# A change to a kernel

A Trainium2 kernel in raw Bass. Each change is traced through the code before it is run; then its result is given, and at the end why.

## The inputs

From the reference program:

~~~python
D_MODEL = 1024
BATCH = 1
SEQ = 512
DEPTH = 2
N_MIXERS = 2
PLE_DIM = 256
ATT_HEADS = 16
ATT_HEAD_DIM = 64
ATT_WIDTH = ATT_HEADS * ATT_HEAD_DIM
QUERY_BLOCK = 128
REC_HEADS = 8
REC_KEY_DIM = 128
REC_VAL_DIM = 128
REC_WIDTH = REC_HEADS * REC_KEY_DIM
REC_VWIDTH = REC_HEADS * REC_VAL_DIM
CHUNK = 64
N_ATT_LAYERS = (DEPTH + 1) // 2
N_REC_LAYERS = DEPTH // 2
EPS = 1e-6
DEPTH_2 = 1
HEAD_DIM = 64
N_HEADS_A = 8
N_HEADS_B = 8
WIDTH_A = N_HEADS_A * HEAD_DIM
WIDTH_B = N_HEADS_B * HEAD_DIM
ROPE_DIM = HEAD_DIM // 4
ROPE_THETA = 500000.0
IDX_HEADS = 8
IDX_DIM = 64
TOPK_MAX = 256
BLOCK_Q = 128
D_FF = 4 * D_MODEL
IN_SPLITS = (WIDTH_A, WIDTH_A, WIDTH_A,
             WIDTH_B, WIDTH_B, WIDTH_B,
             IDX_HEADS * IDX_DIM, IDX_DIM,
             IDX_HEADS,
             D_MODEL, D_MODEL)
IN_COLS = sum(IN_SPLITS)
_drawn_inputs = setup_inputs
def setup_inputs(seed=0):
    out = dict(first_inputs(seed))
    for name, value in second_inputs(seed + 1).items():
        if name != "x":
            out[name + "_2"] = value
    return out
def setup_inputs(seed=0):
    import zlib
    import numpy as np
    out = dict(_drawn_inputs(seed))
    spreads = {}
    factors = {'b_ada_2': 4.807, 'g_post_mix_2': 3.677, 'g_pre_ffn_2': 3.712, 'g_post_ffn_2': 3.82}
    for name, (base, spread) in spreads.items():
        noise = np.random.default_rng([zlib.crc32(name.encode()), seed]).standard_normal(out[name].shape)
        drawn = base * np.exp(spread * noise) if base else spread * noise
        out[name] = __import__('jax').numpy.asarray(drawn.astype(out[name].dtype))
    for name, factor in factors.items():
        out[name] = (out[name] * factor).astype(out[name].dtype)
    return out
~~~

## The kernel

This version passes the check below. Parts that the changes do not touch are left out, as marked.

~~~python
from contextlib import ExitStack
import numpy as np
import concourse.bass as bass
from concourse import mybir
P = 128
T = 512
TT = T // P
D = 1024
KT = D // P
G = 512
HD = 64
NEG = -3.0e38
EPS = 1e-6
TOPK = min(256, T // 4)
ISCALE = (64 ** -0.5) * (8 ** -0.5)
STK_UNIT = [(0, 0), (1, 0), (2, 0), (2, 256)]
STK_COLS = [512, 384, 384]
GATE_A = [3, 7, 0, 4, 1, 5, 2, 6]
GATE_B = [3, 7, 0, 4, 1, 5, 2, 6]
# ... lines 20 to 25 stand in the diff
ALU = mybir.AluOpType
ACT = mybir.ActivationFunctionType
AX = mybir.AxisListType
TV = "DDDDAADDADDAA"
TV_T, TV_V, TV_G = (0, 2, 6, 9), (5, 8, 11, 12), 4
MID = "AAAADDDDAAAADDDD"
MID_T = (4, 6, 12, 14)
def out_stages(l, extra):
    return [(f"outa{l}", "DDDD", 2, 0, 0), (f"pt{l}", "DD", 0, 0, 0), *extra, (f"outb{l}", "DDDD", 2, 0, 0),
            (f"mid{l}", MID, 2, 0, 0), (f"pg{l}", "A" * 7, 4, 8, 0)]
STAGES = [
    ("tv0", "AAAA", 2, 0, 0), ("v0", "AAAA", 2, 0, 0), ("fl0", "A", 0, 0, 0), ("q0", "A" * 8, 4, 0, 0), ("ka0", "AAAA", 2, 0, 0),
    ("ada_r", "A", 0, 0, 0), ("kb0", "AAAA", 2, 0, 0), ("ada_c", "A", 0, 0, 0), ("g0", "", 4, 0, 0),
    *out_stages(0, []),
    ("tv1", TV, 2, 0, 0), ("v1", "AAAA", 2, 0, 0), ("fq1", "A" * 16, 8, 8, 0), ("ada_l", "D", 0, 0, 0), ("g1", "", 4, 0, 0),
    *out_stages(1, [("modt", "A", 0, 0, 0)]),
    ("tv2", TV, 2, 0, 0), ("qi2", "AAAAAAADDDAA", 2, 4, 0), ("vb2", "AAAAAAA" * 4, 2, 0, 0), ("qka2", "A" * 16, 4, 8, 0),
    ("b2", "A" * 8, 4, 0, 0), ("ga2", "", 4, 0, 0), ("gb2", "", 4, 0, 0), ("merge2", "A" * 16, 4, 16, 8),
    ("outa2", "DDDD", 2, 0, 0), ("outb2", "DDDD", 2, 0, 0), ("norm3", "D" * 8 + "AAAA", 2, 4, 4),
    ("ffn", "AAAADDDDDDDD" * 7 + "D" * 8, 30, 28, 28),
# ... lines 46 to 65 left out
    def after(self, ins):
        self.mark(ins)
        self.wait()
def build(nc, a):
    ctx = ExitStack()
    with ctx:
# ... lines 72 to 77 left out
        slots = sb("slots", [P, 4 * 4096])
        at = {x: slots_at + 4 * 4096 * j for j, x in enumerate("ABCD")}
        slot = {x: slots[:, 4096 * j:4096 * j + 4096] for j, x in enumerate("ABCD")}
        feat = {x: slot[x][:, :].rearrange("p (k t) -> p k t", k=KT) for x in "ABCD"}
        tok = {x: slot[x][:, :].rearrange("p (t d) -> p t d", t=TT) for x in "ABCD"}
        xh, xl = sb("xh", [P, KT, T], F32R), sb("xl", [P, KT, T], F32R)
        y_at = nc.sbuf_base
        yh = sb("yh", [P, KT, T], F32R)
        yl_at = nc.sbuf_base
        yl = sb("yl", [P, KT, T], F32R)
        wk = nc.alloc_sbuf_tensor_at("work_hi", [P, KT, T], F32, offset=y_at)
        wl = nc.alloc_sbuf_tensor_at("work_lo", [P, KT, T], F32, offset=yl_at)
# ... lines 90 to 101 left out
        grow = sb("gain_row", [P, D])
        mask_at = nc.sbuf_base
        mask = sb("causal_mask", [P, T])
        stick = nc.alloc_sbuf_tensor_at("stick_sums", [P, 2 * P], F32R, offset=grow_at)
# ... lines 106 to 110 left out
        small = sb("small_columns", [P, P + KT])
        gain0 = small[:, P:P + KT]
# ... lines 113 to 117 left out
        lbc = sb("lb_cols", [P, 6, KT])
# ... lines 119 to 123 left out
        perm = slot["D"][:, 3072:3200]
        rope = [slot["D"][:, 2048:2560], slot["D"][:, 2560:3072]]
        dup, perm_dup = slot["D"][:, 3200:3328], slot["D"][:, 3328:3456]
        wki = slot["B"][:, 2 * D:3 * D].rearrange("p (k n) -> p k n", k=KT)
        wki_h = nc.alloc_sbuf_tensor_at("w_ki_hi", [P, KT, P], F32R, offset=at["B"] + 12288)
        wki_l = nc.alloc_sbuf_tensor_at("w_ki_lo", [P, KT, P], F32R, offset=at["B"] + 8192)
# ... lines 130 to 136 left out
        tok_p = slot["C"][:, 0:1024].rearrange("p (t d) -> p t d", t=TT)
        junk = [slot["C"][:, 2048 + D * j:3072 + D * j] for j in range(2)]
        mod_rows = slot["C"][0:48, 1024:1152]
        p_h = nc.alloc_sbuf_tensor_at("p_hi", [P, 2, T], F32R, offset=at["D"])
        p_l = nc.alloc_sbuf_tensor_at("p_lo", [P, 2, T], F32R, offset=at["D"] + 4096)
        g_row, s_row = slot["B"][:, 0:D], slot["B"][:, D:2 * D]
        g_row3, s_row3 = slot["A"][:, 0:D], slot["A"][:, D:2 * D]
        wfl = slot["B"][:, 3 * D:4 * D].rearrange("p (k n) -> p k n", k=KT)
        wfl_h = nc.alloc_sbuf_tensor_at("w_fl_hi", [P, KT, P], F32R, offset=at["B"] + 4096)
        wfl_l = nc.alloc_sbuf_tensor_at("w_fl_lo", [P, KT, P], F32R, offset=at["B"] + 8192)
        tri, ones = stick[:, 0:P], stick[:, P:2 * P]
        strict, strict_neg = grow[:, 2 * P:3 * P], grow[:, 3 * P:4 * P]
        stk_sp = [[feat["A"][:, 3 * e + u, :] for u in range(3)] for e in range(2)]
        stk_at = [[feat["A"][:, 6, :], feat["A"][:, 7, :], slot["C"][:, 0:G]],
                  [slot["C"][:, j * D:j * D + G] for j in (1, 2, 3)]]
        stk_hi = [[ev_r[:, 0, :], ev_r[:, 1, :], mask_r[:, :]], [grow_r[:, :], yh[:, 7, :], yl[:, 7, :]]]
        stk_lo = [[stick_lo[:, 3 * e + u, :] for u in range(3)] for e in range(2)]
        isc = slot["A"][:, 2048:3328]
# ... lines 155 to 157 left out
            return wk[:, 6 + tile, :] if tile < 2 else feat["A"][:, tile - 2, :]
# ... lines 159 to 167 left out
        top_s = [[ev[:, e, :], ev[:, 2 + e, :], wl[:, 4 + e, :]] for e in range(2)]
# ... lines 169 to 178 left out
        S = {}
        def sg(name):
            if name not in S:
                S[name] = sem(name)
            return S[name]
        def emptied(n):
            return free[WHO[n]], WHO[:n + 1].count(WHO[n])
# ... lines 186 to 197 left out
        def _(sp):
# ... lines 199 to 212 left out
            def load_beside(w, c0):
                for t in range(4):
                    s = slot_of()
                    sp.dma_start(beside_r[s], cols(w, c0 + t * 256, 256, kn=KT)).then_inc(w_landed[s], 16)
# ... lines 217 to 293 left out
        def _(pe):
            def wait_bank(n):
                if n >= 8:
                    pe.wait_ge(*emptied(n - 8))
# ... lines 298 to 310 left out
            def group(n, c, feature_major, act_h=xh, act_l=xl, a0=0, chunks=2, kn=4, ready=None, tile_ready=None, between=None):
                for ch in range(chunks):
                    pe.wait_ge(w_ready, c + (ch - 1))
                    for m in range(4):
                        if ch == 0:
                            wait_bank(n + m)
                            if tile_ready:
                                pe.wait_ge(*tile_ready(m))
# ... lines 319 to 331 left out
            def group_by_halves(n, c, act_h, act_l, tile_ready=None, last=None, ahead_of_last=None):
                for half in range(2):
                    for ch in range(2):
                        if half == 0:
                            pe.wait_ge(w_ready, c + (ch - 1))
                        for m in (2 * half, 2 * half + 1):
                            at_bank = last if last is not None and m == 3 else n + m
                            if ch == 1 and m == 3 and ahead_of_last:
                                ahead_of_last()
                            if ch == 0:
                                wait_bank(at_bank)
                                if tile_ready:
                                    pe.wait_ge(*tile_ready(m))
# ... lines 345 to 351 left out
            def groups(name, count, kinds, skip=0, **kw):
                n0, c0 = BASE[name][0] + 4 * skip, BASE[name][1] + 2 * skip
                for g in range(count):
                    group(n0 + 4 * g, c0 + 2 * g, kinds, **kw)
# ... lines 356 to 366 left out
            def norm_and_values(name, ready):
# ... lines 368 to 374 left out
                for ch in range(2):
                    for m in range(2):
                        if m == 0:
                            pe.wait_ge(w_ready, c + (ch - 1))
                        if ch == 0:
                            pe.wait_ge(*emptied(n0 + TV_T[m] + 1))
# ... lines 381 to 390 left out
                for m in range(2, 4):
                    pe.wait_ge(*emptied(n0 + TV_T[m] + 1))
# ... lines 393 to 398 left out
            def beside(x, tile, k):
                c = BASE[x][1] + tile // 2
                cut = slice(tile % 2 * P, tile % 2 * P + P)
                if k == 0:
                    pe.wait_ge(sg(x + "_free"), tile + 1)
                    pe.wait_ge(w_ready, c - 1)
                w_h, w_l = beside_h[c % SLOTS][:, k, cut], beside_l[c % SLOTS][:, k, cut]
                pe.matmul(ps[:, 7, :], w_h, xh[:, k, :], start=k == 0, stop=False)
                pe.matmul(ps[:, 7, :], w_h, xl[:, k, :], start=False, stop=False)
                mm = pe.matmul(ps[:, 7, :], w_l, xh[:, k, :], start=False, stop=k == 7)
                if k == 7:
                    mm.then_inc(sg(x + "_full"), 1)
                    if tile % 2:
                        pe.drain().then_inc(w_free, 1)
            def all_banks_free(name):
                for n in range(BASE[name][0] - 8, BASE[name][0]):
                    pe.wait_ge(*emptied(n))
            def attention(x, pairs, bias, side, probs, turned, q_of, k_of, v_of):
                steps, per = 4 * pairs, pairs // 2
                for t in range(steps + 3):
                    if t < steps:
                        i, q = divmod(t, 4)
                        kw = (q + 1) * P
                        banks = [ps[:, 2 * e + t % 2, 0:kw] for e in range(2)]
                        if t >= 2:
                            pe.wait_ge(sg(x + "_max"), 2 * (t - 1))
                        for e in range(2):
                            hs = slice(HD * e, HD * e + HD)
                            mm = pe.matmul(banks[e], q_of(i)[hs, q * P:q * P + P], k_of(i)[hs, 0:kw], start=True, stop=not bias)
                            if not bias:
                                mm.then_inc(sg(x + "_scores"), 1)
                        if bias:
                            for e in range(2):
                                hs = slice(HD * e, HD * e + HD)
                                pe.matmul(banks[e], sel_neg[hs, 2 * i + e:2 * i + e + 1].broadcast_to([HD, P]), bias_k[hs, 0:kw],
                                          start=False, stop=True).then_inc(sg(x + "_scores"), 1)
                    if 2 <= t < steps + 2:
                        b = t - 2
                        for e in range(2):
                            pe.wait_ge(sg(x + "_norm"), 2 * b + (e + 1))
                            if b >= 1:
                                pe.wait_ge(sg(x + "_evac"), 2 * b + e - 1)
                            for j in range(b % 4 + 1):
                                mm = pe.transpose(ps[:, 4 + e, j * P:j * P + P], probs[e][b % 3][:, j * P:j * P + P], ident[:, :])
                            mm.then_inc(sg(x + "_turned"), 1)
                    if t >= 3:
                        b = t - 3
                        i, q = divmod(b, 4)
                        if q == 0 and i >= 1:
                            pe.wait_ge(sg(x + "_out"), i)
                        pe.wait_ge(sg(x + "_evac"), 2 * b + 2)
                        for j in range(q + 1):
                            for e in range(2):
# ... lines 452 to 462 stand in the diff
                pe.wait_ge(sg("v_lo"), k + 1)
                for m in range(TT):
                    mm = three(bank(n0 + m), k // 4, k % 4, xh, xl, k, m, False, k == 0, k == KT - 1)
                    if k == KT - 1:
                        mm.then_inc(bank_full, 1)
                if k == 3:
                    mm.then_inc(w_free, 1)
            pe.drain().then_inc(w_free, 1)
            def row_of_roots(ch, m):
                if ch == 0 and m == 0:
                    pe.wait_ge(const_in, 16)
                    pe.wait_ge(*emptied(n0))
                    for t in range(TT):
                        mm = pe.matmul(ps[:, 0, t * P:t * P + P], stat[:, 32 + t:33 + t].broadcast_to([P, P]), ident[:, :], start=True, stop=True)
                    mm.then_inc(sg("row_full"), 1)
            groups("v0", 1, False, between=row_of_roots)
            n = BASE["fl0"][0]
            pe.wait_ge(sg("fl_split"), 1)
            wait_bank(n)
            for k in range(KT):
# ... lines 483 to 486 left out
                mm = pe.matmul(bank(n), wfl_l[:, k, :], xh[:, k, :], start=False, stop=k == KT - 1)
# ... lines 488 to 492 left out
                if ch == 0 and m == 3:
                    pe.wait_ge(sg("ada_acc"), 8)
                    wait_bank(n)
                    for g in range(2):
                        for q in range(4):
                            mm = pe.matmul(bank(n)[32 * q:32 * q + 32, :], one_in_32[:, 2 - g:34 - g], ada_acc[4 * g + q],
                                           start=g == 0, stop=g == 1)
                    mm.then_inc(bank_full, 1)
            groups("kb0", 1, True, between=modulation_rows)
            n = BASE["ada_c"][0]
            pe.wait_ge(*emptied(BASE["ada_r"][0]))
            wait_bank(n)
            picks = ident[:, :].rearrange("p (q r) -> p r q", q=4)
            for c in range(4):
                mm = pe.matmul(bank(n)[:, 8 * c:8 * c + 8], ada_rows[:, c * P:c * P + P], picks[:, 0:2, :], start=True, stop=True)
            mm.then_inc(bank_full, 1)
            all_banks_free("outa0")
            pe.wait_ge(sg("fox_bias"), 1)
            attention("fox", 8, True, "g0", fox_s, fox_p, lambda i: feat["A"][:, i, :], lambda i: feat["B"][:, i, :],
# ... lines 512 to 518 stand in the diff
                    wait_bank(n + k)
                    for t in range(TT):
                        tr = pe.transpose(bank(n + k)[:, t * P:t * P + P], tok_p[:, t, k * P:k * P + P], ident[:, :])
                    tr.then_inc(bank_full, 1)
                if l == 1:
                    n = BASE["modt"][0]
                    wait_bank(n)
                    pe.wait_ge(sg("mod_ready"), 1)
                    pe.transpose(bank(n)[:, 0:P], small[:, 0:P], ident[:, :]).then_inc(bank_full, 1)
                groups(f"outb{l}", 1, False, act_h=yh, act_l=yl)
                n0, c0, _, _ = BASE[f"mid{l}"]
                pe.wait_ge(*emptied(BASE[f"pt{l}"][0] + 1))
                for half in range(2):
                    group(n0 + 8 * half, c0 + half, False, act_h=p_h, act_l=p_l, chunks=1, kn=2)
                    for t in (2 * half, 2 * half + 1):
                        turn(n0 + MID_T[t], t, h, (sg(f"post{l}"), t + 1))
                groups(f"pg{l}", 1, False, tile_ready=lambda m: emptied(n0 + MID_T[m] + 1))
                group_by_halves(BASE[f"pg{l}"][0] + 4, BASE[f"pg{l}"][1] + 2, xh, xl, last=gate_bank(l, 7),
                                ahead_of_last=lambda: first_turns(f"tv{l + 1}", sg(f"tv{l + 1}_xn")))
            def turn_output(i, e, b):
# ... lines 539 to 564 left out
            pe.sem_inc(bank_full, 1)
            all_banks_free("outa1")
            pe.sem_inc(sg("rec_full"), 2)
            pe.wait_ge(sg("f_ready"), KT)
            pe.wait_ge(sg("r_cleared"), 1)
            for i in range(4):
                q_, k_ = [feat["A"][:, 2 * i + e, :] for e in range(2)], [feat["C"][:, 2 * i + e, :] for e in range(2)]
                for s in range(8):
                    for e in range(2):
# ... lines 574 to 587 left out
                        for unit in [u] if u < 8 else [] if u == 8 else [u - 1] if u < 15 else []:
                            beside("g1", 2 * i + unit // 8, unit % 8)
# ... lines 590 to 600 left out
                for unit in (14, 15):
                    beside("g1", 2 * i + unit // 8, unit % 8)
# ... lines 603 to 624 left out
            def permuted(n, m, matrix, src):
                pe.wait_ge(*emptied(m))
# ... lines 627 to 636 left out
            for k in range(KT):
                pe.matmul(bank(n + 4), wki_h[:, k, :], xh[:, k, :], start=k == 0, stop=False)
                pe.matmul(bank(n + 4), wki_h[:, k, :], xl[:, k, :], start=False, stop=False)
                mm = pe.matmul(bank(n + 4), wki_l[:, k, :], xh[:, k, :], start=False, stop=k == KT - 1)
# ... lines 641 to 653 left out
            for m in range(TT):
# ... lines 655 to 667 left out
                for q in range(1, TT):
                    kw = (q + 1) * P
                    for e in range(2):
                        wait_bank(n + 2 * q + e - 1)
                    for e in range(2):
                        hs = slice(HD * e, HD * e + HD)
                        pe.matmul(bank(n + 2 * q + e - 1)[:, 0:kw], feat["A"][hs, m, q * P:q * P + P], ki_raw[hs, 0:kw],
# ... lines 675 to 683 left out
            attention("top", 4, False, "ga2", top_s, top_p, lambda i: feat["B"][:, i, :], lambda i: feat["B"][:, 4 + i, :],
# ... lines 685 to 695 left out
            def stick_first(i, u):
                if i > 0:
                    pe.wait_ge(sg("stk_att"), stk(i - 1, 1, u))
                for j in [j for j in reversed(range(TT)) if STK_UNIT[j][0] == u]:
                    stick_scores(i, j, True)
            def stick_sums(i, j):
                pe.wait_ge(sg("stk_sp"), stk(i, 1, STK_UNIT[j][0]))
                stick_scores(i, j, False)
                for e in range(2):
                    for j2 in range(j, TT):
                        u, o = STK_UNIT[j2]
                        cut = slice(o, o + (TT - j2) * P)
                        pe.matmul(unit_bank(e, j, j2), tri if j2 == j else ones, stk_hi[e][u][:, cut], start=False, stop=False)
                        mm = pe.matmul(unit_bank(e, j, j2), tri if j2 == j else ones, stk_lo[e][u][:, cut], start=False, stop=j2 == TT - 1)
                    if j < 3:
                        mm.then_inc(sg("stk_r"), 1)
            def stick_beside(i, units):
                for unit in units:
                    beside("gb2", 2 * i + unit // 8, unit % 8)
# ... lines 715 to 720 stand in the diff
                stick_sums(i, 2)
                stick_beside(i, range(10, 11))
                stick_sums(i, 1)
                stick_beside(i, range(11, 12))
                stick_sums(i, 0)
                stick_beside(i, range(12, 14))
                if i < 3:
                    stick_first(i + 1, 2)
                    stick_first(i + 1, 1)
                stick_beside(i, range(14, 16))
                if i > 0:
                    pe.wait_ge(sg("stk_out"), i)
                for j in range(TT):
                    for e in range(2):
                        hs, v0 = slice(HD * e, HD * e + HD), G + i * P + HD * e
                        u, o = STK_UNIT[j]
                        pe.wait_ge(sg("stk_att"), stk(i, e, u))
                        mm = pe.matmul(ps[hs, 6, j * P:T], tok["C"][:, j, v0:v0 + HD], stk_at[e][u][:, o:o + (TT - j) * P],
                                       start=j == 0, stop=j == TT - 1)
# ... lines 740 to 760 left out
            pe.wait_ge(*emptied(n0 + 3))
# ... lines 762 to 766 left out
            pe.wait_ge(*emptied(n0 + 7))
# ... lines 768 to 784 left out
        def _(act):
            A = Chain(act, act_self)
# ... lines 787 to 796 left out
            def empty(n, dst, func=ACT.Copy, **kw):
                act.wait_ge(bank_full, n + 1)
                act.activation(dst, ps[:, n % 8, :], func, **kw).then_inc(free["A"], 1)
            def empty_to_ev(n, u, func=ACT.Copy, **kw):
                act.wait_ge(ev_free, u + 1)
                empty(n, ev[:, u % 4, :], func, **kw)
# ... lines 803 to 835 left out
            def empty_all(name, count, dst, skip=0, **kw):
                for m in range(count):
                    empty(BASE[name][0] + skip + m, dst(m), **kw)
            def empty_groups(name, count, dst, skip=0, **kw):
                for g in range(count):
                    high_after(name, skip // 2 + 2 * g)
                    empty_all(name, 4, lambda m: dst(4 * g + m), skip=skip + 4 * g, **kw)
# ... lines 843 to 845 left out
            def out_and_ple(l):
                if l == 0:
                    act.wait_ge(sg("fox_out"), 8)
                act.dma_start(tok_p, a["p"][l, 0].rearrange("(t p) d -> p t d", p=P)).then_inc(sg("p_in"), 16)
                if l == 1:
                    act.wait_ge(sg("post0"), TT)
                    act.dma_start(grow[:, :], a["norm_post"][1].partition_broadcast(P)).then_inc(sg("gain_row_in"), 16)
# ... lines 853 to 862 left out
                if l == 1:
# ... lines 864 to 866 left out
                    act.wait_ge(*emptied(n))
# ... lines 868 to 885 left out
                else:
# ... lines 887 to 889 left out
                    act.dma_start(wki, a["c_w_ki"].rearrange("p (k n) -> p k n", k=KT)).then_inc(sg("ki_in"), 16)
# ... lines 891 to 904 left out
                        turned(name, BASE[name][0] + TV_T[0], 0)
                        turned(name, BASE[name][0] + TV_T[1], 1)
                        high_after(f"pg{l}", 3)
                    gate(m)
                    if m == 1:
                        high_after(f"pg{l}", 1)
                    if m in (1, 2, 3):
                        square_of_half(m - 1)
                    if m == 3:
                        square_of_half(3)
                    if m == 5:
                        square_of_half(4)
                        square_of_half(5)
                square_of_half(6)
                square_of_half(7)
                norm_and_values(name, (lambda m: tok["D"][:, m, 0:G]) if l == 0 else (lambda m: tok["C"][:, m, 0:G]))
            def beside(x, tile, dst):
                act.wait_ge(sg(x + "_full"), tile + 1)
                act.activation(dst, ps[:, 7, :], ACT.Copy).then_inc(sg(x + "_free"), 1)
# ... lines 924 to 930 stand in the diff
                    if t < steps:
                        for e in range(2):
                            x_, c = probs[e][t % 3][:, 0:(t % 4 + 1) * P], 2 * (t % 4) + e
                            act.wait_ge(sg(x + "_max"), 2 * t + (e + 1))
                            act.activation(x_, x_, ACT.Exp, scale=-1.0, bias=nmax[:, c:c + 1], accum_out=esum[:, c:c + 1])\
                               .then_inc(sg(x + "_exp"), 1)
                    if t >= 2:
                        b = t - 2
                        kw = (b % 4 + 1) * P
                        for e in range(2):
                            act.wait_ge(sg(x + "_turned"), 2 * b + (e + 1))
# ... lines 942 to 947 stand in the diff
                act.activation(g, ps[:, 7, :], ACT.Copy, scale=0.5).then_inc(sg("g0_free"), 1)
                act.wait_ge(sg("g0_free"), tile + 2)
                act.activation(th, g, ACT.Tanh).then_inc(sg("g0_tanh"), 1)
            act.dma_start(small[:, :], a["c_small"]).then_inc(sg("small_in"), 16)
            act.dma_start(ident[:, :], a["c_ident"]).then_inc(const_in, 16)
            act.wait_ge(sg("small_in"), 16)
            A.after(act.activation(stat[:, 40:48], c_col, ACT.Silu))
            act.sem_inc(sg("c_silu"), 1)
            for k in range(KT):
                act.wait_ge(sg(f"first_in{k // 2}"), 32 if k % 4 < 2 else 16)
                act.activation(xh[:, k, :], x_cols[:, k, :], ACT.Copy, scale=gain0[:, k:k + 1]).then_inc(sg("first_hi"), 1)
                if k % 4 == 2:
                    act.wait_ge(w_landed[k // 4], 16)
                act.activation(wh[k // 4][:, k % 4, :], raw[k // 4][:, k % 4, :], ACT.Copy).then_inc(sg("first_hi"), 1)
            highs[0] = 2
            act.dma_start(wfl, a["c_w_fl"].rearrange("p (k n) -> p k n", k=KT)).then_inc(sg("fl_in"), 16)
            act.dma_start(mask[:, :], a["c_mask"]).then_inc(late_in, 16)
            act.dma_start(grow[:, :], a["norm_post"][0].partition_broadcast(P)).then_inc(sg("gain_row_in"), 16)
            act.preload_act_table_set("sqrt_and_others")
# ... lines 967 to 982 left out
            act.wait_ge(*emptied(n))
# ... lines 984 to 999 left out
            act.sem_inc(sg("g0_free"), 1)
            attention("fox", 8, "g0", fox_s, fox_p, gate_of_fox)
# ... lines 1002 to 1013 left out
            act.wait_ge(sg("f_ready"), KT)
# ... lines 1015 to 1018 left out
            act.sem_inc(sg("g1_free"), 1)
# ... lines 1020 to 1028 left out
            for i in range(4):
                beside("g1", 2 * i, gate1(2 * i))
# ... lines 1031 to 1041 left out
                beside("g1", 2 * i + 1, gate1(2 * i + 1))
# ... lines 1043 to 1064 left out
            act.dma_start(slot["D"][:, 3072:3456], a["c_perm"]).then_inc(sg("rope_in"), 16)
# ... lines 1066 to 1082 left out
            for m in range(TT):
# ... lines 1084 to 1086 left out
                for j in range(6):
# ... lines 1088 to 1091 left out
                    kw = (j // 2 + 2) * P
                    act.activation(idx_r[b % 4][:, 0:kw], ps[:, (n + 7 * m + j + 1) % 8, 0:kw], ACT.Relu).then_inc(free["A"], 1)
# ... lines 1094 to 1100 left out
            act.dma_start(grow[:, 0:512], a["c_stick"]).then_inc(sg("tri_in"), 16)
            act.sem_inc(sg("ga2_free"), 1)
            attention("top", 4, "ga2", top_s, top_p, lambda tile: beside(
                "ga2", tile, feat["A"][:, tile, :] if tile < 2 else feat["B"][:, GATE_A[tile], :]))
            for k in range(KT):
                src = feat["A"][:, GATE_A.index(k), :] if GATE_A.index(k) < 2 else feat["B"][:, k, :]
                act.activation(feat["B"][:, k, :], src, ACT.Sigmoid).then_inc(sg("gates"), 1)
            act.wait_ge(sg("gates"), KT)
# ... lines 1109 to 1142 left out
            act.dma_start(grow[:, :], mods.ap()[2].partition_broadcast(P)).then_inc(sg("gain_row_in"), 16)
# ... lines 1144 to 1174 left out
            act.dma_start(grow[:, :], mods.ap()[5].partition_broadcast(P)).then_inc(sg("gain_row_in"), 16)
# ... lines 1176 to 1192 left out
            for m in range(8):
                half, t = divmod(m, 4)
                act.wait_ge(*emptied(n + m))
# ... lines 1196 to 1203 left out
        def _(dve):
            V = Chain(dve, dve_self)
            dve.sem_inc(ev_free, 4)
# ... lines 1207 to 1225 left out
            def unit_rows(name, t, g, s=None):
# ... lines 1227 to 1231 left out
                dve.sem_inc(sg(name + "_xn"), 1)
# ... lines 1233 to 1235 left out
            def whole_rows(name, t, g, s=None):
# ... lines 1237 to 1242 left out
                dve.sem_inc(sg(name + "_xn"), 1)
            def first_half(l):
                n = BASE[f"outa{l}"][0]
                dve.wait_ge(sg("gain_row_in"), 16 * (l + 1))
                for m in range(TT):
                    dve.wait_ge(sg(f"outa{l}_squared"), m + 1)
                    dve.tensor_tensor(tok["B"][:, m, 0:G], ps[:, (n + m) % 8, :], grow[:, 0:G], ALU.mult).then_inc(free["D"], 1)
            def gain_of_second_half(l, m):
                n = BASE[f"outb{l}"][0] + m
                dve.wait_ge(sg(f"outb{l}_squared"), m + 1)
                V.mark(dve.tensor_tensor(tok["B"][:, m, G:D], ps[:, n % 8, :], grow[:, G:D], ALU.mult))
# ... lines 1254 to 1256 left out
            def new_rows(l, m):
                dve.wait_ge(*emptied(BASE[f"outb{l}"][0] + m))
# ... lines 1259 to 1263 left out
            def out_and_ple(l):
# ... lines 1265 to 1276 left out
                def add_gated(m):
                    half, t = divmod(m, 4)
                    dve.wait_ge(*emptied(gate_bank(l, m)))
                    e = ev[:, (u0 + m) % 4, :]
                    hh = h[:, t, half * G:half * G + G]
                    V.after(dve.tensor_tensor(e, e, tok["A"][:, t, half * G:half * G + G], ALU.mult))
                    V.after(dve.tensor_tensor(hh, hh, e, ALU.add))
                    dve.sem_inc(ev_free, 1)
                    dve.sem_inc(sg(f"pg{l}_h"), 1)
# ... lines 1286 to 1292 left out
                if l:
# ... lines 1294 to 1296 left out
                    dve.sem_inc(sg("ki_split"), 1)
# ... lines 1298 to 1302 left out
                    for t in range(TT):
                        gained(t, g, 0)
                n = BASE[name][0]
                for m in (4, 5):
                    add_gated(m)
                if l:
                    for t in range(2):
                        gained(t, g, 1)
                roots(0)
                unit_rows(name, 0, g, s_)
                unit_rows(name, 1, g, s_)
                add_gated(6)
                lows(name, n + TV_T[0], 0)
                lows(name, n + TV_T[1], 1)
                add_gated(7)
                if l:
                    for t in (2, 3):
                        gained(t, g, 1)
                roots(2)
                unit_rows(name, 2, g, s_)
# ... lines 1323 to 1331 stand in the diff
                        for e in range(2):
                            c = 2 * (t % 4) + e
                            kw = (t % 4 + 1) * P
                            dve.wait_ge(sg(x + "_scores"), 2 * t + (e + 1))
                            if t >= 3:
                                dve.wait_ge(sg(x + "_turned"), 2 * t + (e - 5))
                            dve.tensor_tensor_reduce(probs[e][t % 3][:, 0:kw], ps[:, 2 * e + t % 2, 0:kw], strip(t % 4), -1.0,
                                                     -NEG, ALU.add, ALU.min, nmax[:, c:c + 1]).then_inc(sg(x + "_max"), 1)
                    if 1 <= t <= steps:
                        b = t - 1
                        c = 2 * (b % 4)
                        dve.wait_ge(sg(x + "_exp"), 2 * b + 2)
                        V.after(dve.reciprocal(rsum[:, c:c + 2], esum[:, c:c + 2]))
                        for e in range(2):
                            x_ = probs[e][b % 3][:, 0:(b % 4 + 1) * P]
                            dve.tensor_scalar(x_, x_, rsum[:, c + e:c + e + 1], None, ALU.mult).then_inc(sg(x + "_norm"), 1)
            def gated_output_of_fox(i):
                g, w = feat["A"][:, i, :], feat["B"][:, i, :]
                dve.wait_ge(sg("g0_tanh"), i + 1)
                V.after(dve.scalar_tensor_tensor(out=g, in0=w, scalar=1.0, in1=g, op0=ALU.add, op1=ALU.mult))
                dve.wait_ge(sg("fox_summed"), 4 * i + 4)
                V.after(dve.tensor_tensor(w, ps[:, 6, :], g, ALU.mult))
                dve.sem_inc(sg("fox_out"), 1)
                V.after(dve.tensor_copy(yh[:, i, :], w))
                dve.tensor_tensor(yl[:, i, :], w, yh[:, i, :].bitcast(F32), ALU.subtract).then_inc(sg("fox_split"), 1)
            def output_of_top(i):
                dve.wait_ge(sg("top_summed"), 4 * i + 4)
                V.after(dve.tensor_copy(yh[:, i, :], ps[:, 6, :]))
                dve.tensor_tensor(yl[:, i, :], ps[:, 6, :], yh[:, i, :].bitcast(F32), ALU.subtract).then_inc(sg("top_out"), 1)
            def modulation(first, last):
                for n in range(first, last):
                    acc = ada_acc[n]
                    for c in (2 * n, 2 * n + 1):
# ... lines 1365 to 1372 left out
                        dve.sem_inc(sg("ada_used"), 1)
                    dve.sem_inc(sg("ada_acc"), 1)
                    if n == 3:
                        forget_bias()
            def modulation_columns(first, last, sums):
                V.after(dve.tensor_tensor(modc[:, first:last], modc[:, first:last], sums, ALU.add))
            def modulation_gains():
# ... lines 1380 to 1384 left out
                dve.sem_inc(sg("mod_ready"), 1)
            def forget_bias():
# ... lines 1387 to 1396 left out
                dve.sem_inc(sg("fox_bias"), 1)
# ... lines 1398 to 1400 left out
            for k in range(KT):
# ... lines 1402 to 1410 left out
            dve.sem_inc(sg("fl_split"), 1)
            dve.wait_ge(sg("c_silu"), 1)
            dve.wait_ge(sg("row_full"), 1)
            for k in range(KT):
# ... lines 1415 to 1433 left out
            attention("fox", 8, lambda q: mask[:, 384 - q * P:512], fox_s, gated_output_of_fox)
# ... lines 1435 to 1445 left out
            dve.wait_ge(*emptied(BASE["ada_c"][0]))
            modulation_columns(0, 32, msum)
            n0, _, u0, _ = BASE["fq1"]
            for m in range(8):
                dve.wait_ge(*emptied(n0 + m))
# ... lines 1451 to 1453 left out
                dve.sem_inc(ev_free, 1)
# ... lines 1455 to 1460 left out
                dve.sem_inc(sg("f_ready"), 1)
# ... lines 1462 to 1467 left out
            dve.sem_inc(free["D"], 1)
            dve.sem_inc(sg("r_cleared"), 1)
# ... lines 1470 to 1484 left out
            for i in range(4):
                q_, k_ = [feat["A"][:, 2 * i + e, :] for e in range(2)], [feat["C"][:, 2 * i + e, :] for e in range(2)]
                def decay(e, s):
                    dve.wait_ge(sg("lev_used"), 16 * i + (2 * s + e - 1))
                    if s == 1:
                        V.after(dve.tensor_tensor(q_[e], q_[e], feat["B"][:, 2 * i + e, :], ALU.mult))
                        dve.sem_inc(sg("lev_qk"), 1)
# ... lines 1492 to 1499 left out
                    dve.sem_inc(sg("lev_qk" if s < 8 else "kd_ready"), 1)
                def keep(e, s):
# ... lines 1502 to 1507 left out
                    dve.sem_inc(sg("lev_kept"), 1)
# ... lines 1509 to 1517 left out
                for e in range(2):
                    dve.wait_ge(sg("state_add"), 2 * i + (e + 1))
                    for j in range(TT - 1):
# ... lines 1521 to 1527 left out
                        dve.sem_inc(sg("state"), 1)
# ... lines 1529 to 1539 left out
            def rope_tile(n, u, dst):
                dve.wait_ge(*emptied(n))
# ... lines 1542 to 1546 left out
                dve.sem_inc(ev_free, 1)
            n, _, u, _ = BASE["qi2"]
            ki_sin, turned = feat["A"][:, 4, :], ps[:, (n + 9) % 8, :].rearrange("p (t c) -> p t c", t=TT)
            dve.wait_ge(bank_full, n + 10)
            V.mark(dve.tensor_tensor(ki_raw, ps[:, (n + 7) % 8, :], rope[0], ALU.mult))
            V.mark(dve.tensor_tensor(ki_sin, ps[:, (n + 8) % 8, :], rope[1], ALU.mult))
            V.after(dve.tensor_scalar(stat2[:, 0:32].rearrange("p (t h) -> p t h", t=TT), turned[:, :, 64:72], ISCALE, None, ALU.mult))
            dve.sem_inc(free["D"], 3)
            V.after(dve.tensor_tensor(ki_raw, ki_raw, ki_sin, ALU.add))
            dve.sem_inc(sg("ki_ready"), 1)
            def index_sums(m):
                for j in range(6):
                    b, q, hh = 6 * m + j, j // 2 + 1, 2 * m + j % 2
                    kw = (q + 1) * P
                    strip = isc[:, KOFF[q]:KOFF[q] + kw]
                    dve.wait_ge(*emptied(BASE["vb2"][0] + 7 * m + j + 1))
                    V.after(dve.scalar_tensor_tensor(out=strip, in0=idx_r[b % 4][:, 0:kw],
                                                     scalar=stat2[:, 8 * q + hh:8 * q + hh + 1],
                                                     in1=mask[:, 384 - q * P:512] if hh == 0 else strip,
                                                     op0=ALU.mult, op1=ALU.add))
                    dve.sem_inc(sg("idx_acc"), 1)
            for m, b in enumerate((5, 6, 10, 11)):
                rope_tile(n + b, u + m, feat["A"][:, m, :])
# ... lines 1570 to 1576 stand in the diff
                V.after(dve.tensor_copy(w, strip))
                for r in range(TOPK // 8):
# ... lines 1579 to 1588 stand in the diff
                V.after(dve.tensor_scalar(strip, w, 1.0, -NEG, ALU.subtract, ALU.mult))
            V.after(dve.tensor_copy(isc[:, 0:P], mask[:, 384:512]))
            choose(1)
            n, _, u, _ = BASE["qka2"]
            for m in range(4):
                rope_tile(n + 4 + m, u + m, feat["B"][:, m, :])
            choose(2)
            for m in range(4):
# ... lines 1597 to 1606 stand in the diff
            def each(mask_, u):
                return mask_.unsqueeze(1).broadcast_to([P, 2 if u == 2 else 1, P])
            def stick_masks(i, u):
                for e in range(2):
                    dve.wait_ge(sg("stk_r"), stk(i, e, u))
                    x = diagonals(ps[:, 3 * e + u, :], u)
                    dve.tensor_tensor(x, x, each(strict_neg, u), ALU.add).then_inc(sg("stk_arg"), 1)
            def stick_split(i, e, u):
                w = STK_COLS[u]
                x, hi, lo = stk_sp[e][u][:, 0:w], stk_hi[e][u][:, 0:w], stk_lo[e][u][:, 0:w]
                dve.wait_ge(sg("stk_ln"), stk(i, e, u))
                V.after(dve.scalar_tensor_tensor(out=x, in0=ps[:, 3 * e + u, 0:w], scalar=0.0, in1=x, op0=ALU.max, op1=ALU.add))
                V.after(dve.tensor_tensor(diagonals(x, u), diagonals(x, u), each(strict, u), ALU.mult))
                V.after(dve.tensor_copy(hi, x))
                dve.tensor_tensor(lo, x, hi.bitcast(F32), ALU.subtract).then_inc(sg("stk_sp"), 1)
            for i in range(4):
                stick_split(i, 0, 2)
                dve.wait_ge(sg("gb2_full"), 2 * i + 1)
                dve.tensor_copy(ev[:, 0, :] if i == 0 else feat["D"][:, i - 1, :], ps[:, 7, :]).then_inc(sg("gb2_free"), 1)
# ... lines 1626 to 1641 left out
            for g in range(4):
                for m in range(4):
                    k = 4 * (g // 2) + m
                    dve.wait_ge(*emptied(n0 + 4 * g + m))
                    dve.wait_ge(sg("gates"), KT + (k + 1 if g % 2 else 4 * (g // 2)))
# ... lines 1647 to 1654 left out
                    dve.sem_inc(ev_free, 1)
# ... lines 1656 to 1672 left out
            def squared_relu(n, u, s, i):
                for m in range(4):
                    dve.wait_ge(*emptied(n + m))
# ... lines 1676 to 1680 left out
            for i in range(1, 9):
# ... lines 1682 to 1684 left out
                if i > 0:
                    for m in range(8 if i < 8 else 4):
# ... lines 1687 to 1690 left out
                        else:
                            dve.wait_ge(*emptied(n + m - (12 if i < 8 else 8)))
# ... lines 1693 to 1696 left out
            for t in range(TT):
                dve.wait_ge(*emptied(n + t))
                V.after(dve.tensor_tensor(tok["D"][:, t, 0:G], tok["B"][:, t, 0:G], grow[:, 0:G], ALU.mult))
            for t in range(TT):
# ... lines 1701 to 1704 left out
                dve.wait_ge(*emptied(n + m))
                V.mark(dve.tensor_tensor(tok["D"][:, t, G:D], y, grow[:, G:D], ALU.mult))
# ... lines 1707 to 1710 left out
def constants():
# ... lines 1712 to 1721 left out
    stick = np.concatenate([-(s >= t).astype(np.float32), -np.ones((P, P), np.float32), (s < t).astype(np.float32),
# ... lines 1723 to 1735 left out
    return {
        "c_ident": np.eye(P, dtype=np.float32), "c_mask": causal, "c_levels": levels.reshape(P, 192),
        "c_stick": stick, "c_cos": fcos, "c_sin": fsin, "c_perm": perm.reshape(P, 3 * P),
# ... lines 1739 to 1741 left out
def packed(x):
# ... lines 1743 to 1750 left out
    w_f = w_f.reshape(KT, P, P).transpose(1, 0, 2).reshape(P, KT * P)
    w_ki = np.zeros((D, P), np.float32)
    w_ki[:, 0:72] = x["w_in_2"][0][:, 7 * G:7 * G + 72]
    w_ki = w_ki.reshape(KT, P, P).transpose(1, 0, 2).reshape(P, KT * P)
# ... lines 1755 to 1770 left out
~~~

## The check

Each version is built for the chip and then run in the instruction-level simulator with its race detector on. The run must end, and the outputs must be finite and agree with the reference within bounds. A version can fail by a data race, a semaphore race, a deadlock, NaN or inf, wrong values, a read of memory that it has not written, or a refusal by the build. The simulator fills memory that was never written with NaN and refuses most reads of bytes that still belong to an earlier tile.

## Change 1, to the kernel above

~~~diff
--- before.py
+++ after.py
@@ -20,6 +20,7 @@
 TREE = {4: 0, 8: 128, 16: 192, 32: 224, 64: 240, 128: 248}
 KOFF = [0, 128, 384, 768]
 SPREAD = {4: [(), (0, 1, 2), (3, 4, 5), (6, 7)], 2: [(0, 1, 2), (3, 4, 5, 6, 7)]}
+LAST_SPREAD = {4: [(), (0, 1), (2,), (3,), (4, 5), (6, 7)], 2: [(0,), (1, 2), (3, 4), (5, 6, 7)]}
 F32 = mybir.dt.float32
 F32R = mybir.dt.float32r
 I32 = mybir.dt.int32
@@ -452,11 +453,9 @@
                                 mm = pe.matmul(ps[HD * e:HD * e + HD, 6, q * P:q * P + P], v_of(j, 2 * i + e),
                                                turned[e][b % 2][:, j * P:j * P + P], start=j == 0, stop=j == q)
                         mm.then_inc(sg(x + "_summed"), 1)
-                    if t < steps:
-                        for k in SPREAD[per][t % per]:
-                            beside(side, t // per, k)
-                pe.wait_ge(sg(x + "_out"), pairs)
-                pe.wait_ge(sg(side + "_free"), KT + 1)
+                    last = t - (steps - per)
+                    for k in SPREAD[per][t % per] if last < 0 else LAST_SPREAD[per][last] if last < per + 2 else ():
+                        beside(side, min(t // per, KT - 1), k)
             n0 = BASE["tv0"][0]
             for k in range(KT):
                 pe.wait_ge(sg("x_lo"), k + 1)
@@ -512,7 +511,10 @@
                       lambda j, hd: tok["C"][:, j, HD * hd:HD * hd + HD])
             def out_and_ple(l):
                 groups(f"outa{l}", 1, False, act_h=yh, act_l=yl, ready=(sg("rec_split" if l else "fox_split"), 0),
+                       tile_ready=None if l else lambda m: (sg("fox_out"), 8 if m == 3 else 7),
                        between=last_pair_turned if l else None)
+                if l == 0:
+                    pe.wait_ge(sg("g0_free"), KT + 1)
                 n = BASE[f"pt{l}"][0]
                 pe.wait_ge(sg("p_in"), 16 * (l + 1))
                 for k in range(2):
@@ -715,6 +717,8 @@
             pe.wait_ge(sg("tri_ready"), 1)
             for u in (2, 1, 0):
                 stick_first(0, u)
+            pe.wait_ge(sg("top_out"), 4)
+            pe.wait_ge(sg("ga2_free"), KT + 1)
             for i in range(4):
                 stick_beside(i, range(0, 10))
                 stick_sums(i, 3)
@@ -924,7 +928,7 @@
             def attention(x, pairs, side, probs, turned, emptied):
                 steps, per = 4 * pairs, pairs // 2
                 for t in range(steps + 2):
-                    if t % per == 0 and 0 < t <= steps:
+                    if t % per == 0 and 0 < t < steps:
                         emptied(t // per - 1)
                     if t % per == 1 and t // per % 2 == 0 and t > 1:
                         high_after(side, t // per // 2 - 1)
@@ -942,6 +946,8 @@
                             if b >= 2:
                                 act.wait_ge(sg(x + "_summed"), b - 1)
                             act.activation(turned[e][b % 2][:, 0:kw], ps[:, 4 + e, 0:kw], ACT.Copy).then_inc(sg(x + "_evac"), 1)
+                emptied(KT - 1)
+                act.wait_ge(sg(side + "_free"), KT + 1)
             def gate_of_fox(tile):
                 g, th = feat["A"][:, tile, :], feat["B"][:, tile, :]
                 act.wait_ge(sg("g0_full"), tile + 1)
@@ -1323,9 +1329,11 @@
                 unit_rows(name, 3, g, s_)
                 lows(name, n + TV_T[2], 2)
                 lows(name, n + TV_T[3], 3)
-            def attention(x, pairs, strip, probs, output):
+            def attention(x, pairs, strip, probs, output, beside=None):
                 steps = 4 * pairs
                 for t in range(steps + 4):
+                    if beside:
+                        beside(t)
                     if t >= 7 and t % 4 == 3:
                         output(t // 4 - 1)
                     if t < steps:
@@ -1570,7 +1578,7 @@
                 if m > 0:
                     index_sums(m - 1)
             index_sums(3)
-            tw, eq = slot["A"][:, 0:512], slot["A"][:, 512:1024]
+            tw, eq = slot["A"][:, 1024:1536], slot["A"][:, 1536:2048]
             def choose(q):
                 kw = (q + 1) * P
                 strip, w, e = isc[:, KOFF[q]:KOFF[q] + kw], tw[:, 0:kw], eq[:, 0:kw]
@@ -1579,10 +1587,19 @@
                     V.after(dve.max(m8[:, :], w))
                     if r < TOPK // 8 - 1:
                         V.after(dve.match_replace(w, m8[:, :], w, NEG))
+                if q < 3:
+                    compare(q)
+                    keep_ties(q)
+            def compare(q):
+                kw = (q + 1) * P
+                strip, w, e = isc[:, KOFF[q]:KOFF[q] + kw], tw[:, 0:kw], eq[:, 0:kw]
                 V.after(dve.tensor_scalar(e, strip, m8[:, 7:8], None, ALU.is_equal))
                 V.after(dve.tensor_scalar(w, strip, m8[:, 7:8], None, ALU.is_gt))
                 V.after(dve.tensor_reduce(stat[:, 24:25], w, AX.X, ALU.add))
                 V.after(dve.tensor_scalar(stat[:, 25:26], stat[:, 24:25], -1.0, float(TOPK), ALU.mult, ALU.add))
+            def keep_ties(q):
+                kw = (q + 1) * P
+                strip, w, e = isc[:, KOFF[q]:KOFF[q] + kw], tw[:, 0:kw], eq[:, 0:kw]
                 V.after(dve.tensor_tensor_scan(strip, e, e, 0.0, ALU.add, ALU.bypass))
                 V.after(dve.scalar_tensor_tensor(out=e, in0=strip, scalar=stat[:, 25:26], in1=e, op0=ALU.is_le, op1=ALU.mult))
                 V.after(dve.tensor_tensor(w, w, e, ALU.add))
@@ -1597,10 +1614,16 @@
                 rope_tile(n + 12 + m, u + 4 + m, feat["B"][:, 4 + m, :])
             choose(3)
             dve.wait_ge(*emptied(BASE["merge2"][0] - 1))
-            dve.wait_ge(sg("tri_in"), 16)
-            V.after(dve.tensor_copy(stick[:, :], grow[:, 0:2 * P]))
-            dve.sem_inc(sg("tri_ready"), 1)
-            attention("top", 4, lambda q: isc[:, KOFF[q]:KOFF[q] + (q + 1) * P], top_s, output_of_top)
+            def last_strip(step):
+                if step == 1:
+                    compare(3)
+                if step == 3:
+                    keep_ties(3)
+                if step == 4:
+                    dve.wait_ge(sg("tri_in"), 16)
+                    V.after(dve.tensor_copy(stick[:, :], grow[:, 0:2 * P]))
+                    dve.sem_inc(sg("tri_ready"), 1)
+            attention("top", 4, lambda q: isc[:, KOFF[q]:KOFF[q] + (q + 1) * P], top_s, output_of_top, last_strip)
             dve.sem_inc(sg("gb2_free"), 1)
             def diagonals(x, u):
                 return x[:, 0:384].rearrange("p (a c) -> p a c", c=P)[:, 0:3:2, :] if u == 2 else x[:, 0:P].unsqueeze(1)
~~~

### Trace

**Step 1. Inventory, in diff order.**
- `LAST_SPREAD`: new constant, k lists for the last side tile.
- PE `attention`: side matmuls (bank 7) of tile 7 are spread to `per + 2` steps. The waits `x_out >= pairs` and `side_free >= KT + 1` are removed.
- PE `out_and_ple`: `tile_ready` on `fox_out` for outa0; `g0_free >= 9` before pt0.
- PE stick: `top_out >= 4` and `ga2_free >= 9` after the three `stick_first(0, u)`.
- ACT `attention`: `emptied(7)` moves from t = steps to after the loop, with a wait on its own semaphore.
- DVE `attention`: hook `beside(t)`.
- DVE: `tw`, `eq` move from slot A 0:1024 to 1024:2048.
- DVE: `choose` is split; for q = 3, `compare` runs at step 1, `keep_ties` at step 3, and the tri copy at step 4.

**Step 2. Does tile 7 get each k once?** For fox, pairs 8, per 4, steps 32. `last = t - 28` runs 0..5 for t = 28..33, giving (), 0 1, 2, 3, 4 5, 6 7. The loop reaches t = 34, where last = 6 gives (). `min(t // 4, 7)` gives 7 at t = 32 and 33. First trips use SPREAD: t = 0 nothing, t = 1 k 0..2; middle t = 16 starts tile 4. For top, per 2, steps 16: t = 14..17 give 0 / 1 2 / 3 4 / 5 6 7, and t = 18 gives (). All eight appear, in order, so `start` and `stop` fall right, and the drain increments `w_free` once.

**Step 3. Can ACT and PE block each other at the tail?** ACT at t = 33 runs `high_after(side, 3)` (33 % 4 = 1, 33 // 4 = 8) before evacuating b = 31. Its body is left out; assume that it needs the slot freed by tile 7. PE reaches k = 7 at its t = 33 after transposes of b = 31, needing `fox_norm` 64 and `fox_evac` 61 and 62, and sums of b = 30, needing `evac` 62. ACT gave evac 62 at t = 32; DVE gives norm 64 at t = 32 from `exp` 64, which ACT gave at t = 31. PE needs nothing from ACT's t = 33, so the chain is acyclic. For top: PE t = 17 needs norm 32, given by DVE t = 16, and evac 30, given by ACT t = 16. Same result. Tile 7's k = 0 waits `side_free >= 8`: ACT's `emptied(6)` at t = 28 (top: 14) makes 1 + 7 = 8, and it needs `full` 7, posted by PE at t = 27 (13).

**Step 4. Does the late `emptied(7)` overwrite or starve anything?** `gate_of_fox(7)` writes feat A[7] and B[7], the query and key of pair 7. ACT is past exp of t = 31, which waited for maxima and hence for the scores. DVE's `output(7)` comes at t = 35 and waits `g0_tanh` 8; ACT reaches it without needing `fox_out` 8. The added wait 9 is met by 1 + 8 increments. For top, tile 7 goes to B[GATE_A[7]] = B[6], key of pair 2, long finished; the self wait orders it before the sigmoid reads.

**Step 5. outa0 without the removed waits: which banks?** Stage lengths before outa0: 4+4+1+8+4+1+4+1+0 = 27, so m = 0..3 use banks 3, 4, 5, 6, and pt0 uses 7 and 0. Is `fox_out >= 7` enough for bank 3? DVE's `output(6)` is at t = 31 before the reduce of t = 31, which reads bank 3, so it alone is not. But PE waited `fox_norm` 64 at t = 33; that norm follows exp 64, which follows max 64. Bank 3 is clear by that route. Banks 4 and 5: PE waited `fox_evac >= 64` at t = 34. Bank 6: m = 3 waits `fox_out` 8, raised after the `V.after` read of `ps[:, 6, :]`.

Bank 7 at pt0: `pe.wait_ge(sg("g0_free"), KT + 1)` stands before it. Bank 0 was last read at t = 30, covered by norm.

The reads of yh and yl: `fox_out` is incremented before the split, so the removed wait never covered all of them; `ready=(sg("fox_split"), 0)` does, its use being in left-out lines. `tile_ready(m)` returns a pair, which `pe.wait_ge(*tile_ready(m))` accepts.

**Step 6. Slot C after fox.** The p load overwrites fox's values in slot C. ACT's `act.wait_ge(sg("fox_out"), 8)` implies `fox_summed` 32. Junk writes by ACT come later on the same queue.

**Step 7. `stick_first(0, u)` ahead of `top_out`.** The score units are in `ps[:, 3 * e + u, :]`, banks 0..5. Banks 0..3 are released by `top_norm` 32, 4 and 5 by `top_evac` 32 at PE t = 18. Bank 6 still belongs to `output_of_top(3)`, bank 7 to ACT; the first writes there follow the two moved waits, and `beside("gb2")` also waits `gb2_free`.

Could ACT now overwrite top's values early? `stk_at` includes `slot["C"][:, 0:G]`, which is top's V. ACT acts on the stick scores, issued after the last sums; the Trainium skill (TensorE) states that MATMULs complete in program order. A score completion therefore implies that the V reads ended. DVE's stick work follows `output_of_top(3)` on its queue.

**Step 8. Are slot A 1024:2048 free for `tw` and `eq`?** These are feat A[2] and A[3], rotated index queries. `index_sums(3)` waits for ACT to empty the relu banks of m = 3, so PE's products from them are complete. `isc` starts at 2048, so 1536:2048 does not reach it. During attention ACT writes A[0] at t = 2 and A[1] at t = 4, which the old place would have met; the new one does not. `stk_sp` reuse of A[2] and A[3] comes after `top_max` of t = 15, later on DVE than step 3. The location of `top_p` is in left-out lines.

**Step 9. Is strip 3 ready when read?** DVE t = 1: `compare(3)` reads `isc[:, 768:1280]` and m8 from the last max. t = 3: `keep_ties(3)` ends in `V.after` writing strip, then the reduce of t = 3 is the first reader. Strips 0, 1, 2 serve t = 0, 1, 2. Between them `stat[:, 25:26]` must survive; attention writes nmax, esum and rsum, whose columns are left out. No printed line puts them on column 25. Names `compare` and `keep_ties` exist before `choose(1)` runs. Operands are the same SBUF kinds as before.

**Step 10. The tri copy at step 4.** The `tri_in` transfer is issued by ACT before its attention; nothing there waits on DVE beyond reach. PE needs `tri_ready` only after attention, and DVE raises it at step 4. `stick` aliases grow, and attention top reads no printed grow bytes. No cycle arises.

**Step 11. Weighing.** No fault follows from the printed lines. The riskiest new access is the outa0 write of bank 3, where `fox_out` 7 is too early; it is closed by `pe.wait_ge(sg(x + "_norm"), 2 * b + (e + 1))` at b = 31. Next come `tw` and `eq` in A[2:4], closed by the waits in `index_sums(3)`. The remaining doubt is the hidden placement of `top_p` and the stat columns. The forecast is a pass.

Verdict before the run: it passes the check (chance of passing: 86 in 100).

### Result

The version passed the check. It also gave the right result on a Trainium2 chip.

## Why change 1 passed

A near version failed with a data race:

~~~text
RaceCondition: Single-core race (core 0)
READ(slots) without proper synchronization with prior op WRITE(slots) which is Activation instruction #709, but this READ is only synchronized with Activation instructions through #705.
Prior Instruction I-11397 : ACT Activation wait:S[ga2_full]>=8 out=[dt.float32@slots_set+7168:[[16384, 128], [1, 512]]] in=[dt.float32@banks_set+3584:[[4096, 128], [1, 512]], 0, 1, 0] func=ActivationFunctionType.Copy  update:S[ga2_free]++1
Current Instruction I-11404 : ACT Activation out=[dt.float32@slots_set+7168:[[16384, 128], [1, 512]]] in=[dt.float32@slots_set+7168:[[16384, 128], [1, 512]], 0, 1, 0] func=ActivationFunctionType.Sigmoid  update:S[gates]++1
~~~

From that version to this one:

~~~diff
--- before.py
+++ after.py
@@ -948,4 +948,5 @@
                             act.activation(turned[e][b % 2][:, 0:kw], ps[:, 4 + e, 0:kw], ACT.Copy).then_inc(sg(x + "_evac"), 1)
                 emptied(KT - 1)
+                act.wait_ge(sg(side + "_free"), KT + 1)
             def gate_of_fox(tile):
                 g, th = feat["A"][:, tile, :], feat["B"][:, tile, :]
~~~

In the near version the race is on `slots` at element 7168. Slot B starts at 4096 and (7168 - 4096) / 512 = 6, so this is `feat["B"][:, 6, :]`. The prior write waits for `ga2_full` 8 and copies bank 7 (3584 / 512): it is tile 7 of `beside("ga2", ...)`, sent to B[GATE_A[7]] = B[6]. The read is the sigmoid loop's trip k = 6.

Both instructions run on ACT, yet the message counts the read as synchronized only through #705 while the write is #709. Issue order on one queue does not show that the write has landed. That rule comes from the message. The Trainium skill's PSUM page calls ScalarE's queue strict FIFO, and its VectorE page still reports a ScalarE accumulator output read stale by the next op.

The change moves `emptied(KT - 1)` to the very end of `attention`, directly ahead of the sigmoid loop. The line `act.wait_ge(sg(side + "_free"), KT + 1)` closes the gap: `ga2_free` gets one seed and eight copies, so 9 means that tile 7 is written. For fox, `gate_of_fox(7)` already waits for `g0_free` 9.

In the kernel before the change the copy stood at t = 16, ahead of the last evacuations and `high_after(side, 3)` at t = 17.

The trace in hindsight. The forecast was right. Step 4 decided it: "the self wait orders it before the sigmoid reads", with tile 7 rightly placed in B[6]. Step 11 ranked the outa0 write of bank 3 as riskiest and did not name this pair; the bank 3 ordering was not run without its protection. Step 3 assumed the body of `high_after`. Step 5 rested `fox_split` on left-out lines, and steps 8 and 9 left open where `top_p` lies and which columns nmax, esum and rsum use. The pass settles those doubts for the check; the given chip run was also right.

To carry over. When an engine's write is moved to the end of a routine, next to a read of the same bytes on the same engine, check for a wait on the write's own completion semaphore at its final count.
